# A change to a kernel

A Trainium2 kernel in raw Bass. Each change is traced through the code before it is run; then its result is given, and at the end why.

## The inputs

From the reference program:

~~~python
D_MODEL = 1024
BATCH = 1
SEQ = 512
DEPTH = 1
D_MIX = D_MODEL
HG_HEADS = 4
HG_DK = 128
HG_DV = 128
HG_WIDTH = HG_HEADS * HG_DV
HG_CHUNK = 64
SA_HEADS = 4
SA_HEAD_DIM = 64
SA_WIDTH = SA_HEADS * SA_HEAD_DIM
IDX_HEADS = 8
IDX_DIM = 32
IDX_TOPK_MAX = 256
IDX_TOPK_DIV = 4
Q_BLOCK = 128
CV_WIDTH = D_MIX - HG_WIDTH - SA_WIDTH
CV_WIDTH_FILTER = 31
D_FF = 4 * D_MODEL
N_MOD = 6
EPS = 1e-6
NEG_BIG = -1e30
TINY = 1e-30
IN_SIZES = (
    HG_HEADS * HG_DK,
    HG_HEADS * HG_DK,
    HG_WIDTH,
    HG_WIDTH,
    SA_WIDTH,
    SA_WIDTH,
    SA_WIDTH,
    IDX_HEADS * IDX_DIM,
    IDX_DIM,
    IDX_HEADS,
    2 * CV_WIDTH,
)
D_IN = sum(IN_SIZES)
DEPTH_2 = 2
N_MIXERS = 2
RMS_EPS = 1e-6
LN_EPS = 1e-5
CHUNK = 128
A_WIDTH = 2 * D_MODEL
A_GROUPS = 8
A_GROUP_DIM = A_WIDTH // A_GROUPS
B_WIDTH = 3 * D_MODEL // 2
B_HEADS = 12
B_HEAD_DIM = B_WIDTH // B_HEADS
CONV_WIDTH = 4
RG_C = 8.0
N_A_LAYERS = (DEPTH_2 + 1) // 2
N_B_LAYERS = DEPTH_2 // 2
def setup_inputs(seed=0):
    out = dict(first_inputs(seed))
    for name, value in second_inputs(seed + 1).items():
        if name != "x":
            out[name + "_2"] = value
    return out
def setup_inputs(seed=0):
    import zlib
    import numpy as np
    out = dict(_drawn_inputs(seed))
    spreads = {}
    factors = {'norm_mix_w': 4.0,
     'hg_onorm_w': 6.915,
     'cv_b': 23.832,
     'cv_ln_w': 30.001,
     'cv_ln_b': 64.0,
     'a_ln_w_2': 4.4,
     'a_ln_b_2': 8.0,
     'a_b_s_2': 3.26,
     'b_gate_a_b_2': 62.244,
     'b_gate_x_b_2': 31.39,
     'norm_mlp_w': 6.442}
    for name, (base, spread) in spreads.items():
        noise = np.random.default_rng([zlib.crc32(name.encode()), seed]).standard_normal(out[name].shape)
        drawn = base * np.exp(spread * noise) if base else spread * noise
        out[name] = __import__('jax').numpy.asarray(drawn.astype(out[name].dtype))
    for name, factor in factors.items():
        out[name] = (out[name] * factor).astype(out[name].dtype)
    return out
~~~

## The kernel

This version passes the check below. Parts that the changes do not touch are left out, as marked.

~~~python
from contextlib import ExitStack
import concourse.bass as bass
from concourse import mybir
P = 128
ALU = mybir.AluOpType
ACT = mybir.ActivationFunctionType
F32 = mybir.dt.float32
F32R = mybir.dt.float32r
I32 = mybir.dt.int32
AX_X = mybir.AxisListType.X
TOK = 512
D = 1024
# ... lines 13 to 29 left out
RING = 4
LEAD = 3
# ... lines 32 to 56 left out
STREAM = [t for k in range(KT) for t in (ADA_PE[k], ADA_DVE[k])] + [("w", u) for u in range(LEAD)]
for _u in range(N_IN + KT - LEAD):
    STREAM += [("w", _u + LEAD)] + [ADA_DVE[n] for n in ADA_AT.get(_u, ())]
# ... lines 60 to 63 left out
U_V = U_FF + 64
U_UG = U_V + 16
U_B = U_UG + 48
U_BOUT = U_B + 2 * B_HEADS
U_END = U_BOUT + 16
H_MIX, H_OMIX, H_FF, H_HID, H_SGU, H_Y, H_RG, H_YB = 0, 8, 16, 24, 56, 64, 80, 88
# ... lines 70 to 91 left out
assert all(sum(b in r for rs in ROUNDS_AT.values() for r in rs) == TOPK // 8 for b in (1, 2, 3))
PRODUCTS_AT = {5: 2, 6: 4, 7: 4, 8: 3, 9: 3, 10: 2, 11: 2, 12: 3, 13: 3, 14: 3, 15: 5, 16: 5, 17: 5, 18: 5, 19: 5, 20: 5, 21: 1}
N_PRODUCTS = CVT * (TAPS - 1)
assert sum(PRODUCTS_AT.values()) == N_PRODUCTS
# ... lines 96 to 102 left out
class Chain:
# ... lines 104 to 109 left out
    def wait(self, value=None):
# ... lines 111 to 114 left out
    def loop(self, i, start, steps, first=0):
        self.n = start + (i - first) * steps if first else start + i * steps
def build(nc, a, out):
    with ExitStack() as ctx:
# ... lines 119 to 122 left out
        banks = ctx.enter_context(nc.psum_tensor("banks", [P, 8, TOK], F32))
        xT = sb("xT", [P, KT, TOK])
        h_hi = sb("h_hi", [P, KT, TOK], F32R)
# ... lines 126 to 202 left out
        e0 = sb("e0", [P, 2, TOK], F32, sg)
# ... lines 204 to 207 left out
        e1 = sb("e1", [P, 2, TOK], F32, sg)
        e2 = sb("e2", [P, 2, TOK], F32, sg)
# ... lines 210 to 228 left out
        w_used = sem("w_used")
# ... lines 230 to 232 left out
        h_hi_made = sem("h_hi_made")
        h_ready = sem("h_ready")
# ... lines 235 to 261 left out
        ssq_zero, relu_sq, v_gelu, wsum_made = sem("ssq_zero"), sem("relu_sq"), sem("v_gelu"), sem("wsum_made")
# ... lines 263 to 267 left out
        v_copied, v_aff, v_inner, v_tanh, v_stat = sem("v_copied"), sem("v_aff"), sem("v_inner"), sem("v_tanh"), sem("v_stat")
        v_var, v_root, vh_made, mixed = sem("v_var"), sem("v_root"), sem("vh_made"), sem("mixed")
        u_sq, u_inner, u_tanh, g_sig = sem("u_sq"), sem("u_inner"), sem("u_tanh"), sem("g_sig")
        ug_made, ugp_made, y_out = sem("ug_made"), sem("ugp_made"), sem("y_out")
# ... lines 272 to 283 left out
        def hi_unit(act, u, i=0):
            d = raw_index(u)
            act.wait_ge(raw_in[d % RING], 16 * (d // RING + 1) + 16 * i)
            if u >= RING:
                act.wait_ge(w_used, u - RING + 1 + RING * i)
            src, dst = raw[:, d % RING, :], w_hi[:, u % RING, :]
            if u == 2:
                for s, t in index_parts(src, dst):
                    ins = act.activation(t, s, ACT.Copy)
                ins.then_inc(split_hi, 1)
            else:
                act.activation(dst, src, ACT.Copy).then_inc(split_hi, 1)
        def lo_unit(dve, u, i=0):
            d = raw_index(u)
            dve.wait_ge(split_hi, u + 1 + RING * i)
            src, hi, dst = raw[:, d % RING, :], w_hi[:, u % RING, :].bitcast(F32), w_lo[:, u % RING, :]
            if u == 2:
                for (s, t), (_, h) in zip(index_parts(src, dst), index_parts(src, hi)):
                    ins = dve.tensor_tensor(t, s, h, ALU.subtract)
                ins.then_inc(split_lo, 1)
            else:
                dve.tensor_tensor(dst, src, hi, ALU.subtract).then_inc(split_lo, 1)
# ... lines 306 to 313 left out
        def three(pe, dst, l_hi, l_lo, r_hi, r_lo, first, last):
            pe.matmul(dst, l_hi, r_hi, start=first, stop=False)
# ... lines 316 to 347 left out
        def _(sp):
# ... lines 349 to 385 left out
            def stream(base, count, source, gate_tiles=False):
                with sp.Fori(0, count // RING) as i:
# ... lines 388 to 394 left out
                    for s in range(2 * gate_tiles):
                        sp.wait_ge(g2_used, s + 1 + 2 * i)
                        sp.dma_start(ada2[:, s, :], a["ada_w"][0][bass.ds(i * 2 * P + s * P, P), 5 * D:6 * D])\
# ... lines 398 to 402 left out
            for half in range(2):
                stream(U_FF + 32 * half, 16,
                       lambda i, j: (rows(w1, 0, D)[:, :, bass.ds(i * 4 * P + (16 * half + j) * P, P)], P), half == 0)
                stream(U_FF + 32 * half + 16, 16,
                       lambda i, j: (rows(w2, (16 * half + 8 * (j % 2)) * P, (16 * half + 8 * (j % 2) + 8) * P)
                                     [:, :, bass.ds(i * 2 * P + (j // 2) * P, P)], P))
            wa = a["a_w_in_2"][0]
            stream(U_V, 16, lambda i, j: (rows(wa, 2 * P * j, 2 * P * (j + 1))[:, :, bass.ds(i * 512 + A_WIDTH, 512)], 512))
            wo = a["a_w_out_2"][0]
            for half in range(2):
                stream(U_UG + 24 * half, 16,
                       lambda i, j: (rows(wa, 0, D)[:, :, bass.ds(i * 2 * P + (8 * half + j // 2) * P
                                                                   + 2 * A_WIDTH * (j % 2), P)], P))
                stream(U_UG + 24 * half + 16, 8,
                       lambda i, j: (rows(wo, half * D, (half + 1) * D)[:, :, bass.ds(i * 4 * P + j * P, P)], P))
            wb = a["b_w_in_2"][0]
            stream(U_B, 2 * B_HEADS, lambda i, j: (rows(wb, 0, D)[:, :, bass.ds(i * 2 * P + (j // 2) * P + B_WIDTH * (j % 2), P)], P))
            wbo = a["b_w_out_2"][0]
            stream(U_BOUT, 16, lambda i, j: (rows(wbo, 6 * (j % 2) * P, (6 * (j % 2) + 6) * P)
                                             [:, :, bass.ds(i * 2 * P + (j // 2) * P, P)], P))
# ... lines 423 to 428 left out
        def _(pe):
# ... lines 430 to 460 left out
            def first_units(base, dst, ready, r_hi, r_lo, order=range(KT), between={}):
                for n, k in enumerate(order):
                    pe.wait_ge(h_ready, ready + n + 1)
                    for j, bank in enumerate(dst):
# ... lines 465 to 468 left out
                        if n == KT - 1:
                            last.then_inc(w_used, 1)
# ... lines 471 to 499 left out
            def in_unit(u):
                kind = W_IN_UNITS[u]
                pe.wait_ge(split_lo, u + 1)
                if kind[0] == "fm":
# ... lines 504 to 516 left out
                    for k in range(KT):
                        last = three(pe, banks[:, bank, :], unit(w_hi, u, P)[:, k, :], unit(w_lo, u, P)[:, k, :],
                                     h_hi[:, k, :], h_lo[:, k, :], k == 0, k == KT - 1)
                elif kind[0] == "tm2":
                    for t in range(TT):
                        if kind[2] == 0:
                            pe.wait_ge(evac, E_UNIT[U_HF + t])
                        for kk in range(2):
                            k = 2 * kind[2] + kk
                            last = three(pe, banks[:, HI_BANKS[t], :],
                                         h_hi[:, k, t * P:(t + 1) * P], h_lo[:, k, t * P:(t + 1) * P],
                                         unit(w_hi, u, 512)[:, kk, :], unit(w_lo, u, 512)[:, kk, :],
                                         k == 0, k == KT - 1)
                else:
                    for t in range(TT):
# ... lines 532 to 534 left out
                        for kk in range(4):
                            k = 4 * kind[2] + kk
                            l_hi, l_lo = h_hi[:, k, t * P:(t + 1) * P], h_lo[:, k, t * P:(t + 1) * P]
# ... lines 538 to 541 left out
                last.then_inc(w_used, 1)
# ... lines 543 to 741 left out
            first_units(0, (0, 1, 2), H_MIX, h_hi, h_lo)
# ... lines 743 to 745 left out
            def residual_product(i, base, units, nk, src_hi, src_lo, x0, ready=None, b0=0):
                for j in range(RING):
# ... lines 748 to 752 left out
                    for k in range(nk):
                        kk = (j % units) * nk + k
                        if ready is not None and t == 0:
                            pe.wait_ge(h_ready, ready + kk + 1)
                        last = three(pe, banks[:, b0 + t, :], unit(w_hi, u, P)[:, k, :], unit(w_lo, u, P)[:, k, :],
                                     src_hi[:, kk, :], src_lo[:, kk, :], kk == 0, kk == units * nk - 1)
                    last.then_inc(w_used, 1)
            def residual(base, count, *rest):
                with pe.Fori(0, count // RING) as i:
                    residual_product(i, base, *rest)
            first_units(U_OUT, W_OUT_BANKS[0:3], H_OMIX, h_hi, h_lo, OMIX_ORDER, {1: recurrence_means, 3: recurrence_spread})
            for j in range(3, KT):
# ... lines 765 to 768 left out
                for k in range(KT):
                    last = three(pe, banks[:, W_OUT_BANKS[j], :], unit(w_hi, u, P)[:, k, :], unit(w_lo, u, P)[:, k, :],
                                 h_hi[:, k, :], h_lo[:, k, :], k == 0, k == KT - 1)
                last.then_inc(w_used, 1)
# ... lines 773 to 780 left out
            def ff_unit(half, j, i=0):
# ... lines 782 to 784 left out
                for k in range(KT):
                    last = three(pe, banks[:, j, :], unit(w_hi, u, P)[:, k, :], unit(w_lo, u, P)[:, k, :],
                                 h_hi[:, k, :], h_lo[:, k, :], k == 0, k == KT - 1)
                last.then_inc(w_used, 1)
            for half in range(2):
                pe.wait_ge(x_new, X_FF + KT * half)
                if half == 0:
                    first_units(U_FF, (0, 1, 2), H_FF, h_hi, h_lo)
                    ff_unit(0, 3)
                with pe.Fori(1 - half, 4) as i:
# ... lines 795 to 806 left out
            def v_unit(g, j):
                u, b0 = U_V + 4 * g + j, 4 * (1 - g % 2)
                pe.wait_ge(split_lo, u + 1)
                for kk in range(2):
                    k = 2 * j + kk
                    if g == 0:
                        pe.wait_ge(h_ready, H_SGU + k + 1)
                    for t in range(TT):
                        last = three(pe, banks[:, b0 + t, :],
                                     h_hi[:, k, t * P:(t + 1) * P], h_lo[:, k, t * P:(t + 1) * P],
                                     unit(w_hi, u, 512)[:, kk, :], unit(w_lo, u, 512)[:, kk, :],
                                     k == 0, k == KT - 1)
                last.then_inc(w_used, 1)
# ... lines 820 to 853 left out
            for half in range(2):
                pe.wait_ge(x_new, X_AO + KT * half)
                def half_unit(cc, s, i):
                    u = U_UG + 24 * half + 2 * cc + s
# ... lines 858 to 862 left out
                    last.then_inc(w_used, 1)
                def mix(cc, i):
                    pe.wait_ge(vh_made, 8 * half + cc + 1 + 2 * i)
                    for t in range(TT):
                        last = pe.matmul(banks[:, 4 * (1 - cc) + 2, t * P:(t + 1) * P], vh[:, cc, t, :],
                                         wcT[:, bass.ds(i + 4 * half, 1), :].rearrange("p g t -> p (g t)"),
                                         start=True, stop=True)
                    last.then_inc(mixed, 1)
# ... lines 871 to 879 left out
                with pe.Fori(1 - half, 4) as i:
                    for cc in range(2):
                        pe.wait_ge(h_ready, H_Y + 8 * half + cc - 1 + 2 * i)
# ... lines 883 to 885 left out
                pe.wait_ge(h_ready, H_Y + 8 * half + 7)
                residual(U_UG + 24 * half + 16, KT, 1, KT, h_hi, h_lo, X_AO + KT * half, H_Y + 8 * half, 4)
# ... lines 888 to 890 left out
            def project(j, dst, read, i):
# ... lines 892 to 897 left out
                for k in range(KT):
                    last = three(pe, banks[:, dst, :], unit(w_hi, u, P)[:, k, :], unit(w_lo, u, P)[:, k, :],
                                 h_hi[:, k, :], h_lo[:, k, :], k == 0, k == KT - 1)
                last.then_inc(w_used, 1)
# ... lines 902 to 908 left out
            first_units(U_B, (0, 1, 4), H_RG, h_hi, h_lo)
            pe.wait_ge(split_lo, U_B + 4)
            for k in range(KT):
                last = three(pe, banks[:, 5, :], unit(w_hi, U_B + 3, P)[:, k, :], unit(w_lo, U_B + 3, P)[:, k, :],
                             h_hi[:, k, :], h_lo[:, k, :], k == 0, k == KT - 1)
            last.then_inc(w_used, 1)
            gates(0, 4, 0)
            gates(1, 6, 0)
            with pe.Fori(1, B_HEADS // 2) as i:
# ... lines 918 to 925 left out
            pe.wait_ge(h_ready, H_YB + B_HEADS - 2)
# ... lines 927 to 933 left out
            part(0, 0, 0, 6).then_inc(w_used, 1)
            part(2, 1, 0, 6)
            part(1, 0, 0, 4)
            pe.wait_ge(h_ready, H_YB + B_HEADS)
            part(1, 0, 4, 6).then_inc(w_used, 1)
            pe.wait_ge(split_lo, U_BOUT + 4)
            part(3, 1, 0, 1).then_inc(w_used, 1)
            part(3, 1, 1, 6).then_inc(w_used, 1)
            with pe.Fori(1, 4) as i:
# ... lines 943 to 963 left out
        def _(act):
            chain = Chain(act, s_act)
            def plain_wait():
                act.wait_ge(consts, 1)
# ... lines 968 to 970 left out
            act.activation(c_act[:, :], cT[:, :], ACT.Sigmoid).then_inc(c_sig, 1)
            for m in range(KT):
# ... lines 973 to 975 left out
                act.activation(sqb[:, m % 2, :], banks[:, m % 4, :], ACT.Square).then_inc(sq_made, 1)
                act.activation(xT[:, m, :], banks[:, m % 4, :], ACT.Copy).then_inc(x_new, 1)
# ... lines 978 to 984 left out
            def shifted(n0, shift):
                for k in range(KT):
                    act.wait_ge(h_scaled, n0 + k + 1)
                    if shift is None:
                        act.activation(h_hi[:, k, :], sqb[:, k % 2, :], ACT.Copy).then_inc(h_hi_made, 1)
                    else:
                        act.activation(h_hi[:, k, :], sqb[:, k % 2, :], ACT.Identity,
                                       bias=mod[:, shift + k:shift + k + 1]).then_inc(h_hi_made, 1)
            act.wait_ge(par_turned, 1)
            act.activation(par[:, :], banks[:, 4, 0:P_TILES * P], ACT.Copy).then_inc(par_ready, 1)
# ... lines 995 to 998 left out
            act.activation(row1[0:1, :].rearrange("p (b n) -> p b n", b=2), banks[0:1, 5:7, :], ACT.Copy)\
               .then_inc(rows_read, 1)
            for u in range(LEAD):
                hi_unit(act, u)
            act.wait_ge(mod_ready, 2)
            shifted(0, 0)
            def read_out(u):
# ... lines 1006 to 1009 left out
                act.wait_ge(w_used, u + 1)
                if kind[0] == "tm4":
                    for n, bank in enumerate(SV_BANKS):
                        act.activation(sv[:, 2 * n:2 * n + 2, :].rearrange("p t n -> p (t n)"), banks[:, bank, :], ACT.Copy)\
                           .then_inc(evac, 1)
                    return
                if kind[0] == "tm2":
                    for t, bank in enumerate(HI_BANKS):
                        act.activation(hv[:, t, :], banks[:, bank, :], ACT.Copy).then_inc(evac, 1)
                    return
                out_ = banks[:, UNIT_BANK[u], :]
                if kind[0] == "ikw":
                    act.activation(ikT[0:3 * IDX_D, :], banks[0:3 * IDX_D, UNIT_BANK[u], :], ACT.Copy)
                    act.activation(ikT[3 * IDX_D:, :], banks[0:IDX_D, UNIT_BANK[u], :], ACT.Copy)
                    act.activation(iwT, banks[3 * IDX_D:, UNIT_BANK[u], :], ACT.Copy,
                                   scale=float(IDX_HEADS * IDX_D) ** -0.5).then_inc(evac, 1)
                elif c in (C_IQ, C_IQ + P):
                    act.activation(iqT[:, (c - C_IQ) // P, :], out_, ACT.Copy).then_inc(evac, 1)
                elif c in (C_SQ, C_SQ + P):
                    act.activation(sqT[:, (c - C_SQ) // P, :], out_, ACT.Copy, scale=float(SA_D) ** -0.5).then_inc(evac, 1)
                elif c in (C_SK, C_SK + P):
                    act.activation(skT[:, (c - C_SK) // P, :], out_, ACT.Copy).then_inc(evac, 1)
                elif c >= C_CU:
                    m, gate = (c - C_CU) % CV // P, (c - C_CU) // CV
                    if gate:
                        act.activation(cacc[:, m, :], out_, ACT.Sigmoid).then_inc(evac, 1)
                    else:
                        act.activation(hpad[:, m, TAPS - 1:], out_, ACT.Copy).then_inc(evac, 1)
                elif c < C_HF:
                    h = c // P
                    chain.step(act.activation(hq[:, h, :], out_, ACT.Copy, scale=float(HG_D) ** -0.5))
                    act.activation(hk[:, h, :], out_, ACT.Sigmoid).then_inc(evac, 1)
                elif c < C_HI:
                    h = (c - C_HF) // P
                    act.wait_ge(score_added, 3 * IDX_HEADS)
                    chain.step(act.activation(hf[:, h, :], out_, ACT.Sigmoid))
                    act.wait_ge(q_made, h + 1)
                    act.activation(hk[:, h, :], out_, ACT.Sigmoid, scale=-1.0).then_inc(evac, 1)
                else:
# ... lines 1049 to 1052 left out
                    act.activation(sqb[:, h % 2, :], out_, ACT.Tanh, scale=0.5).then_inc(g_tanh, 1)
# ... lines 1054 to 1062 left out
            def product(n):
# ... lines 1064 to 1070 left out
                act.activation(weighted_tap(n), hpad[:, m, k:k + TOK], ACT.Copy, scale=pcol("cv_w", CVT * k + m))\
# ... lines 1072 to 1079 left out
            def read_turned(b):
# ... lines 1081 to 1083 left out
                if b == 0:
                    act.activation(pT[:, :, 0:P], banks[:, 6, :].rearrange("p (h n) -> p h n", n=P), ACT.Copy)\
                       .then_inc(pt_read, 1)
                elif b == 1:
                    act.activation(pT[:, :, P:3 * P], banks[:, 4:6, :].rearrange("p b (h n) -> p (b h) n", n=2 * P), ACT.Copy)\
                       .then_inc(pt_read, 1)
                else:
                    n = P * (b + 1)
                    act.activation(pT[:, 0:2, 0:n], banks[:, 4:6, 0:n], ACT.Copy)
                    act.activation(pT[:, 2:4, 0:n], banks[:, 6:8, 0:n], ACT.Copy).then_inc(pt_read, 1)
            def read_first_o():
                act.wait_ge(pv_made, 2)
                act.activation(omix[:, 4:6, 0:2 * P].rearrange("p k (b n) -> p k b n", b=2),
                               banks[:, 2, :].rearrange("p (b k n) -> p k b n", b=2, k=2), ACT.Copy).then_inc(ob_made, 2)
            def read_o(b):
                act.wait_ge(pv_made, b + 1)
                act.activation(omix[:, 4:6, b * P:(b + 1) * P],
                               banks[:, 2, 0:2 * P].rearrange("p (k n) -> p k n", n=P), ACT.Copy).then_inc(ob_made, 1)
            def place_near():
                act.wait_ge(far_zero, 1)
                act.wait_ge(lev_read, N_NEAR)
                for r0 in range(0, P, BLOCK):
                    r = slice(r0, r0 + BLOCK)
                    act.activation(hA[r, :, :, r].rearrange("p h c i -> p (h c) i"), near[r, :, :], ACT.Copy)
            def read_level(l):
                b = LEVELS[l - 1]
                act.wait_ge(lev_made, l + 1)
                for j0 in range(0, P, 2 * b):
                    r, c = slice(j0, j0 + b), slice(j0 + b, j0 + 2 * b)
                    ins = act.activation(hA[r, :, :, c].rearrange("p h c i -> p (h c) i"),
                                         banks[r, 4:8, :].rearrange("p h (c i) -> p (h c) i", i=P)[:, :, c], ACT.Copy)
                ins.then_inc(lev_read, 1)
            def read_keys(c):
# ... lines 1117 to 1119 left out
                act.activation(hKT[:, c % 2, :, :], banks[:, (3, 7, 3)[c], :].rearrange("p (h k) -> p h k", h=HG_HEADS), ACT.Copy)\
                   .then_inc(kt_made, 1)
            def square_out(h):
                act.wait_ge(o_made, h + 1)
                act.activation(hq[:, h, :], banks[:, OUT_BANKS[h], :], ACT.Square).then_inc(osq_made, 1)
            def omix_hi(n):
# ... lines 1126 to 1132 left out
                act.activation(h_hi[:, k, :], omix[:, k, :], ACT.Copy).then_inc(h_hi_made, 1)
            def follow(u):
                if u == U_CU:
                    act.wait_ge(iw_turned, 1)
                    act.activation(iw[:, :, :], banks[:, 2, 0:TT * IDX_D].rearrange("p (t n) -> p t n", t=TT)
                                   [:, :, IDX_D - IDX_HEADS:], ACT.Copy).then_inc(iw_made, 1)
# ... lines 1139 to 1144 left out
                if u == U_ATT:
                    for m in range(CVT):
                        act.wait_ge(cen_made, m + 1)
                        act.activation(hpad[:, m, 0:TOK], cacc[:, m, :], ACT.Square).then_inc(csq_made, 1)
# ... lines 1149 to 1162 left out
                if u == U_ATT + 5:
# ... lines 1164 to 1168 left out
                    hi_unit(act, U_OUT + LEAD)
# ... lines 1170 to 1172 left out
            def lead(u):
# ... lines 1174 to 1178 left out
                if u == U_ATT + 4:
                    for m in range(CVT):
                        act.wait_ge(cn_made, m + 1)
                        chain.link(act.activation(hpad[:, m, 0:TOK], cacc[:, m, :], ACT.Tanh, bias=clb[:, m:m + 1], scale=0.5))
# ... lines 1183 to 1187 left out
            for u in range(N_IN):
                hi_unit(act, u + LEAD)
# ... lines 1190 to 1202 left out
            def residual(base, count, units, x0, q0=None, leads=True, scaled=False):
                def turn(i, lead):
                    for j in range(RING):
                        if lead or j + LEAD < RING:
                            hi_unit(act, base + j + LEAD, i)
                        if (j + 1) % units == 0 and q0 is not None:
# ... lines 1209 to 1211 left out
                            x = xT[:, bass.ds(i * per + t, 1), :].rearrange("p a n -> p (a n)")
                            plain_wait()
                            act.activation(sqb[:, t % 2, :], x, ACT.Square).then_inc(sq_made, 1)
                            if scaled:
                                w = par[:, bass.ds(i * per + (PCOL["final_norm_w"] + t), 1)]
                                act.wait_ge(sq2_added, t + 1 + per * i)
                                plain_wait()
                                act.activation(relu[:, t % 2, :], x, ACT.Square, scale=w).then_inc(sq1_made, 1)
                                plain_wait()
                                act.activation(h_hi[:, bass.ds(i * per + t, 1), :].rearrange("p a n -> p (a n)"), x, ACT.Copy,
                                               scale=scale4[:, bass.ds(i * per + t, 1)]).then_inc(h_hi_made, 1)
                if leads:
                    with act.Fori(0, count // RING) as i:
                        turn(i, True)
                else:
                    with act.Fori(0, count // RING - 1) as i:
                        turn(i, True)
                    turn(count // RING - 1, False)
            for j in range(KT):
                if j:
                    hi_unit(act, U_OUT + j + LEAD)
                act.wait_ge(x_new, X_OUT + j + 1)
                act.wait_ge(sq_added, Q_OUT + j - 1)
                act.activation(sqb[:, j % 2, :], xT[:, j, :], ACT.Square).then_inc(sq_made, 1)
# ... lines 1236 to 1240 left out
            for half in range(2):
                with act.Fori(0, 4) as i:
                    for j in range(RING):
                        u = U_FF + 32 * half + j
                        n = 16 * half + j
                        hi_unit(act, u + LEAD, i)
                        act.wait_ge(w_used, u + 1 + RING * i)
                        act.wait_ge(h_ready, H_HID + n - 1 + RING * i)
                        act.activation(relu[:, j % 2, :], banks[:, j, :], ACT.Relu).then_inc(evac, 1)
                        act.wait_ge(evac, E_FF + n + 1 + RING * i)
                        plain_wait()
                        act.activation(hid_hi[:, bass.ds(i * RING + j, 1), :].rearrange("p a n -> p (a n)"),
                                       relu[:, j % 2, :], ACT.Square).then_inc(h_hi_made, 1)
                if half == 1:
                    act.wait_ge(ws_turned, 1)
                    act.activation(wcT[:, :, :].rearrange("p (b g) t -> p b (g t)", b=2), banks[:, 4:6, :], ACT.Copy)\
# ... lines 1257 to 1259 left out
                chain.link(act.activation(junk[:, :], eps_c[:, 0:1], ACT.Sqrt))
                act.wait_ge(mean2_made, 1)
                act.activation(rs1[:, :], banks[:, 3, 0:TT], ACT.Sqrt, bias=eps_c[:, 0:1]).then_inc(root_made, 1)
                act.activation(rs[:, :], rs[:, :], ACT.Sqrt, bias=eps_c[:, 2:3]).then_inc(root_made, 1)
            def v_spread():
                act.wait_ge(spread_made, 3)
                act.activation(rstd[:, :], banks[:, 0, :], ACT.Copy).then_inc(spread_read, 1)
                act.activation(e2[:, 0, :], banks[:, 1, :], ACT.Copy).then_inc(spread_read, 1)
            for g in range(4):
                for j in range(4):
                    hi_unit(act, U_V + 4 * g + j + LEAD)
                    if g == 0 and j == 0:
                        v_roots()
                    if g == 0 and j == 2:
                        v_spread()
                for k in V_NORMS[g]:
                    act.wait_ge(h_scaled, S_SGU + k + 1)
                    act.activation(n_hi[:, k, :], sqb[:, k % 2, :], ACT.Copy).then_inc(n_hi_made, 1)
                act.wait_ge(w_used, U_V + 4 * g + 4)
                for t in range(TT + 1):
                    n, bank = 4 * g + t, 4 * (1 - g % 2) + t
                    if t < TT:
                        act.activation(vt[:, t, 512 * g:512 * (g + 1)], banks[:, bank, :], ACT.Copy, scale=rs[:, t:t + 1])\
                           .then_inc(v_copied, 1)
                        act.wait_ge(v_stat, V0 + n - 1)
                        act.activation(e0[:, t % 2, :], banks[:, bank, :], ACT.Square, scale=rs[:, t:t + 1]).then_inc(evac, 1)
# ... lines 1286 to 1310 stand in the diff
            act.wait_ge(sp_abs, 1)
            act.activation(spt[:, 1, :], spt[:, 0, :], ACT.Exp, scale=-1.0).then_inc(sp_exp, 1)
            act.wait_ge(pad_zero, 1)
            act.wait_ge(sp_ready, 1)
            def read_x(cc, i):
                act.wait_ge(w_used, U_B + 2 * cc + 1 + RING * i)
                act.activation(xbp[:, cc, B_TAPS:], banks[:, 4 * cc, :], ACT.Copy).then_inc(evac, 1)
            def read_gates(cc, i):
                act.wait_ge(gates_made, cc + 1 + 2 * i)
                plain_wait()
                act.activation(t_r[:, cc, :], banks[:, 4 * cc + 2, :], ACT.Sigmoid,
                               bias=par[:, bass.ds(i * 2 + (PCOL["b_gate_a_b_2"] + cc), 1)]).then_inc(evac, 1)
                plain_wait()
                act.activation(t_i[:, cc, :], banks[:, 4 * cc + 3, :], ACT.Sigmoid,
                               bias=par[:, bass.ds(i * 2 + (PCOL["b_gate_x_b_2"] + cc), 1)]).then_inc(evac, 1)
            def read_g(cc, i):
                act.wait_ge(w_used, U_B + 2 * cc + 2 + RING * i)
                act.activation(t_sg[:, cc, :], banks[:, 4 * cc + 1, :], ACT.Sigmoid).then_inc(g_sig, 1)
            def decay_curves(i):
                for cc in range(2):
                    act.wait_ge(evac, E_RG + (4, 6)[cc] + 6 * i)
                    plain_wait()
                    act.activation(t_a[:, cc, :], t_r[:, cc, :], ACT.Exp,
                                   scale=spt[:, 1, bass.ds(i * 2 + cc, 1)]).then_inc(ra_made, 1)
                for cc in range(2):
                    act.wait_ge(ra_made, cc + 1 + 2 * i)
                    plain_wait()
                    act.activation(t_r[:, cc, :], t_r[:, cc, :], ACT.Tanh,
                                   scale=spt[:, 4, bass.ds(i * 2 + cc, 1)]).then_inc(rt_made, 1)
# ... lines 1340 to 1342 left out
            def yb_high(cc, i):
                act.wait_ge(yb_out, cc + 1 + 2 * i)
                plain_wait()
                act.activation(yb_hi[:, bass.ds(i * 2 + cc, 1), :].rearrange("p a n -> p (a n)"), t_b[:, cc, :],
                               ACT.Copy).then_inc(h_hi_made, 1)
            def turn(i, before):
                hi_unit(act, U_B + LEAD, i)
# ... lines 1350 to 1352 left out
                hi_unit(act, U_B + 1 + LEAD, i)
                hi_unit(act, U_B + 2 + LEAD, i)
# ... lines 1355 to 1360 left out
                hi_unit(act, U_B + 3 + LEAD, i)
# ... lines 1362 to 1364 left out
            with act.Fori(1, B_HEADS // 2) as i:
# ... lines 1366 to 1374 left out
            for t in range(TT):
                act.wait_ge(fin_turned, 1)
                act.activation(y_tok[:, t, 0:512], banks[:, 2 + t, :], ACT.Copy, scale=rs[:, t:t + 1]).then_inc(y_made, 1)
        @block.vector
        def _(dve):
# ... lines 1380 to 1427 left out
            def normalised(n, r0, scale, shift):
# ... lines 1429 to 1434 left out
                def low(k):
                    dve.wait_ge(h_hi_made, r0 + k + 1)
                    t, hi = sqb[:, k % 2, :], h_hi[:, k, :].bitcast(F32)
# ... lines 1438 to 1442 left out
                    ins.then_inc(h_ready, 1)
                if shift is not None:
                    dve.wait_ge(mod_ready, 2 if n == 1 else 5)
                for k in range(KT):
                    if k >= 2:
                        dve.wait_ge(h_ready, r0 + k - 1)
# ... lines 1449 to 1452 left out
                    if n == 1 and k < LEAD:
                        lo_unit(dve, k)
# ... lines 1455 to 1589 left out
            def omix_lo(n):
                k = OMIX_ORDER[n]
                dve.wait_ge(h_hi_made, H_OMIX + n + 1)
                dve.tensor_tensor(h_lo[:, k, :], omix[:, k, :], h_hi[:, k, :].bitcast(F32), ALU.subtract).then_inc(h_ready, 1)
# ... lines 1594 to 1598 left out
            def slot(u):
                lo_unit(dve, u + LEAD)
# ... lines 1601 to 1653 left out
            lo_unit(dve, U_OUT + LEAD)
# ... lines 1655 to 1665 left out
            def residual(base, count, units, x0, q0=None, gate=None, leads=True, scaled=False, last=False, b0=0):
                per = RING // units
                def turn(i, lead):
                    for j in range(RING):
                        if lead or j + LEAD < RING:
                            lo_unit(dve, base + j + LEAD, i)
                        if (j + 1) % units == 0:
                            t = j // units
                            dve.wait_ge(w_used, base + j + 1 + RING * i)
                            x = xT[:, bass.ds(i * per + t, 1), :].rearrange("p a n -> p (a n)")
                            if gate is None:
                                ins = dve.tensor_tensor(x, x, banks[:, b0 + t, :], ALU.add)
                            else:
                                ins = dve.scalar_tensor_tensor(x, banks[:, b0 + t, :], mod[:, bass.ds(i * per + (gate + t), 1)],
# ... lines 1680 to 1685 left out
                            if last:
                                w = par[:, bass.ds(i * per + (PCOL["norm_f_w_2"] + t), 1)]
                                dve.wait_ge(x_new, x0 + t + 1 + per * i)
                                dve.tensor_scalar(x, x, w, None, ALU.mult).then_inc(fin_scaled, 1)
                            if scaled:
# ... lines 1691 to 1694 left out
                                k = bass.ds(i * per + t, 1)
                                dve.wait_ge(h_hi_made, H_SGU + t + 1 + per * i)
                                dve.scalar_tensor_tensor(h_lo[:, k, :].rearrange("p a n -> p (a n)"), x, scale4[:, k],
                                                         h_hi[:, k, :].rearrange("p a n -> p (a n)").bitcast(F32),
                                                         ALU.mult, ALU.subtract).then_inc(h_ready, 1)
                if leads:
                    with dve.Fori(0, count // RING) as i:
                        turn(i, True)
                else:
                    with dve.Fori(0, count // RING - 1) as i:
# ... lines 1705 to 1707 left out
            for j in range(KT):
                if j:
                    lo_unit(dve, U_OUT + j + LEAD)
                for n in ADA_AT.get(N_IN + j, ()):
                    ada_tile(n)
                dve.wait_ge(w_used, U_OUT + j + 1)
# ... lines 1714 to 1728 left out
            for half in range(2):
                with dve.Fori(0, 4) as i:
                    for j in range(RING):
                        n = 16 * half + j
                        lo_unit(dve, U_FF + 32 * half + j + LEAD, i)
                        dve.wait_ge(evac, E_FF + n + 1 + RING * i)
                        dve.wait_ge(h_ready, H_HID + n - 1 + RING * i)
                        dve.tensor_tensor(relu2[:, j % 2, :], relu[:, j % 2, :], relu[:, j % 2, :], ALU.mult)\
                           .then_inc(relu_sq, 1)
                        if half == 0 and j % 2:
# ... lines 1739 to 1741 left out
                            dve.scalar_tensor_tensor(acc2[:, :], ada2[:, s, :], c_act[:, bass.ds(i * 2 + s, 1)], acc2[:, :],
                                                     ALU.mult, ALU.add).then_inc(g2_used, 1)
                        dve.wait_ge(relu_sq, n + 1 + RING * i)
                        dve.wait_ge(h_hi_made, H_HID + n + 1 + RING * i)
                        dve.tensor_tensor(hid_lo[:, bass.ds(i * RING + j, 1), :].rearrange("p a n -> p (a n)"),
                                          relu2[:, j % 2, :],
                                          hid_hi[:, bass.ds(i * RING + j, 1), :].rearrange("p a n -> p (a n)").bitcast(F32),
                                          ALU.subtract).then_inc(h_ready, 1)
# ... lines 1750 to 1771 left out
            def v_norms(ks):
# ... lines 1773 to 1777 left out
                for k in ks:
# ... lines 1779 to 1785 left out
                    dve.scalar_tensor_tensor(xT[:, k, :], xT[:, k, :], pcol("final_norm_w", k), e2[:, 0, :], ALU.mult, ALU.mult)\
                       .then_inc(x_new, 1)
                low(ks[-1])
            for g in range(4):
                for j in range(4):
                    lo_unit(dve, U_V + 4 * g + j + LEAD)
                    if g == 0 and j == 0:
                        v_roots()
                    if g == 0 and j == 1:
                        mask_sums()
                if V_NORMS[g]:
                    v_norms(V_NORMS[g])
                for t in range(TT + 1):
                    if t < TT:
                        n = 4 * g + t
                        e, v = e0[:, t % 2, :], vt[:, t, 512 * g:512 * (g + 1)]
                        dve.wait_ge(evac, E_V + n + 1)
                        dve.wait_ge(v_copied, n + 1)
                        dve.tensor_scalar(e, e, GELU_C * GELU_A, GELU_C, ALU.mult, ALU.add).then_inc(v_aff, 1)
                        dve.wait_ge(v_aff, n + 1)
                        dve.tensor_tensor(e, e, v, ALU.mult).then_inc(v_inner, 1)
                    if t:
                        n = 4 * g + t - 1
                        e, v = e0[:, (t - 1) % 2, :], vt[:, t - 1, 512 * g:512 * (g + 1)]
                        dve.wait_ge(v_tanh, n + 1)
                        dve.scalar_tensor_tensor(v, e, 1.0, v, ALU.add, ALU.mult).then_inc(v_gelu, 1)
                        dve.wait_ge(v_gelu, n + 1)
                        dve.bn_stats(vst[:, t - 1, g, :], v).then_inc(v_stat, 1)
# ... lines 1814 to 1819 stand in the diff
                for t in range(TT):
                    ins = dve.tensor_scalar(vh[:, cc, t, :], vt[:, t, bass.ds(i * 2 * P + c * P, P)],
                                            vmv[:, t, 0:1], vrs[:, t:t + 1], ALU.subtract, ALU.mult)
                ins.then_inc(vh_made, 1)
# ... lines 1824 to 1833 stand in the diff
                    dve.wait_ge(u_aff, c + 1 + 2 * i)
                    dve.tensor_tensor(e, e, banks[:, 4 * (1 - cc), :], ALU.mult).then_inc(u_inner, 1)
                    dve.scalar_tensor_tensor(eb[:, cc, :], wsum[:, bass.ds(i + 4 * half, 1), :].rearrange("p g t -> p (g t)"),
                                             par[:, bass.ds(i * 2 + (PCOL["a_ln_b_2"] + c), 1)],
                                             bsp[:, bass.ds(i + 4 * half, 1), :].rearrange("p g t -> p (g t)"),
                                             ALU.mult, ALU.add).then_inc(eb_made, 1)
                    lo_unit(dve, u + 1 + LEAD, i)
                    dve.wait_ge(u_tanh, c + 1 + 2 * i)
                    dve.scalar_tensor_tensor(e, e, 1.0, banks[:, 4 * (1 - cc), :], ALU.add, ALU.mult).then_inc(u_gelu, 1)
                    dve.wait_ge(g_sig, c + 1 + 2 * i)
                    dve.tensor_tensor(e1[:, cc, :], e1[:, cc, :], banks[:, 4 * (1 - cc) + 1, :], ALU.mult).then_inc(ug_made, 1)
                    dve.wait_ge(mixed, c + 1 + 2 * i)
                    dve.wait_ge(eb_made, c + 1 + 2 * i)
                    dve.scalar_tensor_tensor(e2[:, cc, :].rearrange("p (n t) -> p n t", t=P),
                                             banks[:, 4 * (1 - cc) + 2, :].rearrange("p (n t) -> p n t", t=P),
                                             lnw2[:, bass.ds(i * 2 + c, 1)],
                                             eb[:, cc, :].unsqueeze(1).broadcast_to([P, TT, P]),
                                             ALU.mult, ALU.add).then_inc(s_mixed, 1)
                    dve.wait_ge(s_mixed, c + 1 + 2 * i)
                    dve.wait_ge(ugp_made, c + 1 + 2 * i)
                    dve.tensor_tensor(e2[:, cc, :], e2[:, cc, :], e, ALU.mult).then_inc(y_out, 1)
                    dve.wait_ge(y_out, c + 1 + 2 * i)
                    dve.wait_ge(h_hi_made, H_Y + c + 1 + 2 * i)
                    k = bass.ds(i * 2 + cc, 1)
# ... lines 1858 to 1871 stand in the diff
            dve.wait_ge(x_new, X_BO)
            chain.link(dve.tensor_scalar(m_, lam, -1.0, 0.0, ALU.mult, ALU.max))
            chain.link(dve.tensor_scalar(s_, lam, 0.0, None, ALU.max))
            dve.tensor_tensor(s_, s_, m_, ALU.add).then_inc(sp_abs, 1)
            normalised(5, H_RG, lambda k: pcol("norm_w_2", KT + k), None)
            new_sum(5)
            dve.memset(xbp[:, :, 0:B_TAPS], 0.0).then_inc(pad_zero, 1)
            dve.wait_ge(sp_exp, 1)
            chain.link(dve.tensor_scalar(s_, e_, 2.0, None, ALU.add))
            chain.link(dve.reciprocal(s_, s_))
            chain.link(dve.tensor_tensor(s_, s_, e_, ALU.mult))
            chain.link(dve.tensor_tensor(q_, s_, s_, ALU.mult))
            chain.link(dve.tensor_scalar(o_, q_, 1.0 / 17, None, ALU.mult))
            for k in (15, 13, 11, 9, 7, 5, 3):
                chain.link(dve.scalar_tensor_tensor(o_, o_, 1.0 / k, q_, ALU.add, ALU.mult))
            chain.link(dve.scalar_tensor_tensor(o_, o_, 1.0, s_, ALU.add, ALU.mult))
            chain.link(dve.scalar_tensor_tensor(o_, o_, 2.0, m_, ALU.mult, ALU.add))
            chain.link(dve.tensor_scalar(e_, o_, -RG_C, None, ALU.mult))
            dve.tensor_scalar(o_, o_, RG_C / 2, None, ALU.mult).then_inc(sp_ready, 1)
            def conv(cc, i, first=False):
                dve.wait_ge(evac, E_RG + cc + 1 + 6 * i)
                if not first:
                    dve.wait_ge(gates_made, cc - 1 + 2 * i)
                    dve.wait_ge(ix_made, cc - 1 + 2 * i)
                for k in range(B_TAPS):
                    src = xbp[:, cc, 1 + k:1 + k + TOK]
                    w = par[:, bass.ds(i * 2 + (PCOL["b_conv_w_2"] + B_HEADS * k + cc), 1)]
                    if k == 0:
                        ins = dve.tensor_scalar(xc[:, cc, :], src, w, par[:, bass.ds(i * 2 + (PCOL["b_conv_b_2"] + cc), 1)],
# ... lines 1901 to 1926 left out
            def gated(cc, i):
                dve.wait_ge(evac, E_RG + (4, 6)[cc] + 6 * i)
                dve.tensor_tensor(t_i[:, cc, :], t_i[:, cc, :], xc[:, cc, :], ALU.mult).then_inc(ix_made, 1)
                dve.wait_ge(g_sig, 2 * KT + cc + 1 + 2 * i)
                dve.tensor_tensor(t_g[:, cc, :], t_sg[:, cc, :], banks[:, 4 * cc + 1, :], ALU.mult).then_inc(gg_made, 1)
            def yb_low(cc, i):
                dve.wait_ge(h_hi_made, H_YB + cc + 1 + 2 * i)
                k = bass.ds(i * 2 + cc, 1)
                dve.tensor_tensor(yb_lo[:, k, :].rearrange("p a n -> p (a n)"), t_b[:, cc, :],
                                  yb_hi[:, k, :].rearrange("p a n -> p (a n)").bitcast(F32),
                                  ALU.subtract).then_inc(h_ready, 1)
            def turn(i, before):
                lo_unit(dve, U_B + LEAD, i)
# ... lines 1940 to 1942 left out
                lo_unit(dve, U_B + 1 + LEAD, i)
                lo_unit(dve, U_B + 2 + LEAD, i)
# ... lines 1945 to 1950 left out
                lo_unit(dve, U_B + 3 + LEAD, i)
                gated(1, i)
            turn(0, None)
            with dve.Fori(1, B_HEADS // 2) as i:
# ... lines 1955 to 1968 left out
        def _(pool):
# ... lines 1970 to 2053 left out
            for half in range(2):
                with pool.Fori(0, 4) as i:
                    for cc in range(2):
# ... lines 2057 to 2059 left out
                        pool.tensor_tensor(e0[:, cc, :], e0[:, cc, :], e1[:, cc, :], ALU.mult).then_inc(ugp_made, 1)
            pool.wait_ge(x_new, X_BO)
            def load_gates(cc, i):
                for n, name in enumerate(("b_gate_a_w_2", "b_gate_x_w_2")):
                    w = a[name][0][bass.ds(i * 2 + cc, 1), :, :].rearrange("h i j -> (h i) j")
# ... lines 2065 to 2067 left out
            with pool.Fori(0, B_HEADS // 2 - 1) as i:
# ... lines 2069 to 2090 left out
~~~

## The check

Each version is built for the chip and then run in the instruction-level simulator with its race detector on. The run must end, and the outputs must be finite and agree with the reference within bounds. A version can fail by a data race, a semaphore race, a deadlock, NaN or inf, wrong values, a read of memory that it has not written, or a refusal by the build. The simulator fills memory that was never written with NaN and refuses most reads of bytes that still belong to an earlier tile.

## Change 1, to the kernel above

~~~diff
--- before.py
+++ after.py
@@ -1286,25 +1286,37 @@
                     if t:
                         act.wait_ge(v_inner, n)
                         act.activation(e0[:, (t - 1) % 2, :], e0[:, (t - 1) % 2, :], ACT.Tanh).then_inc(v_tanh, 1)
+            def u_square(cc, i, half):
+                c = 8 * half + cc
+                act.wait_ge(w_used, U_UG + 24 * half + 2 * cc + 1 + RING * i)
+                act.wait_ge(h_ready, H_Y + c - 1 + 2 * i)
+                act.activation(e0[:, cc, :], banks[:, 4 * (1 - cc), :], ACT.Square).then_inc(u_sq, 1)
+            hi_unit(act, U_UG + LEAD)
+            act.wait_ge(v_gelu, 15)
+            u_square(0, 0, 0)
             act.wait_ge(v_var, TT)
             act.activation(vrs[:, :], vmv[:, :, 1], ACT.Sqrt, bias=eps_c[:, 1:2]).then_inc(v_root, 1)
             for half in range(2):
-                with act.Fori(0, 4) as i:
+                def chunk(cc, i, first=False):
+                    u, c = U_UG + 24 * half + 2 * cc, 8 * half + cc
+                    if not first:
+                        hi_unit(act, u + LEAD, i)
+                        u_square(cc, i, half)
+                    act.wait_ge(u_inner, c + 1 + 2 * i)
+                    act.activation(e0[:, cc, :], e0[:, cc, :], ACT.Tanh).then_inc(u_tanh, 1)
+                    hi_unit(act, u + 1 + LEAD, i)
+                    act.wait_ge(w_used, u + 2 + RING * i)
+                    act.activation(e1[:, cc, :], banks[:, 4 * (1 - cc) + 1, :], ACT.Sigmoid).then_inc(g_sig, 1)
+                    act.wait_ge(y_out, c + 1 + 2 * i)
+                    plain_wait()
+                    act.activation(h_hi[:, bass.ds(i * 2 + cc, 1), :].rearrange("p a n -> p (a n)"), e2[:, cc, :],
+                                   ACT.Copy).then_inc(h_hi_made, 1)
+                if half == 0:
+                    chunk(0, 0, True)
+                    chunk(1, 0)
+                with act.Fori(1 - half, 4) as i:
                     for cc in range(2):
-                        u, c = U_UG + 24 * half + 2 * cc, 8 * half + cc
-                        hi_unit(act, u + LEAD, i)
-                        act.wait_ge(w_used, u + 1 + RING * i)
-                        act.wait_ge(h_ready, H_Y + c - 1 + 2 * i)
-                        act.activation(e0[:, cc, :], banks[:, 4 * (1 - cc), :], ACT.Square).then_inc(u_sq, 1)
-                        act.wait_ge(u_inner, c + 1 + 2 * i)
-                        act.activation(e0[:, cc, :], e0[:, cc, :], ACT.Tanh).then_inc(u_tanh, 1)
-                        hi_unit(act, u + 1 + LEAD, i)
-                        act.wait_ge(w_used, u + 2 + RING * i)
-                        act.activation(e1[:, cc, :], banks[:, 4 * (1 - cc) + 1, :], ACT.Sigmoid).then_inc(g_sig, 1)
-                        act.wait_ge(y_out, c + 1 + 2 * i)
-                        plain_wait()
-                        act.activation(h_hi[:, bass.ds(i * 2 + cc, 1), :].rearrange("p a n -> p (a n)"), e2[:, cc, :],
-                                       ACT.Copy).then_inc(h_hi_made, 1)
+                        chunk(cc, i)
                 residual(U_UG + 24 * half + 16, KT, 1, X_AO + KT * half, Q_AO if half else None)
             root(5)
             shifted(S_RG, None)
@@ -1814,6 +1826,7 @@
             dve.wait_ge(v_stat, V0 + 16)
             for t in range(TT):
                 dve.bn_aggr(vmv[:, t, :], vst[:, t, :, :].rearrange("p a n -> p (a n)")).then_inc(v_var, 1)
+            lo_unit(dve, U_UG + LEAD)
             dve.wait_ge(v_root, 1)
             chain.link(dve.reciprocal(vrs[:, :], vrs[:, :]))
             def values(cc, c, i):
@@ -1824,10 +1837,14 @@
             values(0, 0, 0)
             values(1, 1, 0)
             for half in range(2):
-                def chunk(cc, i, ahead):
+                def chunk(cc, i, first, ahead):
                     u, c = U_UG + 24 * half + 2 * cc, 8 * half + cc
                     dve.wait_ge(h_ready, H_Y + c - 1 + 2 * i)
-                    lo_unit(dve, u + LEAD, i)
+                    if not first:
+                        lo_unit(dve, u + LEAD, i)
+                        if ahead:
+                            dve.wait_ge(mixed, c + 2 * i)
+                            values(1 - cc, c + 1, i)
                     e = e0[:, cc, :]
                     dve.wait_ge(u_sq, c + 1 + 2 * i)
                     dve.tensor_scalar(e, e, GELU_C * GELU_A, GELU_C, ALU.mult, ALU.add).then_inc(u_aff, 1)
@@ -1858,14 +1875,15 @@
                     dve.tensor_tensor(h_lo[:, k, :].rearrange("p a n -> p (a n)"), e2[:, cc, :],
                                       h_hi[:, k, :].rearrange("p a n -> p (a n)").bitcast(F32),
                                       ALU.subtract).then_inc(h_ready, 1)
-                    if ahead:
-                        values(cc, c + 2, i)
-                with dve.Fori(0, 4 - half) as i:
+                if half == 0:
+                    chunk(0, 0, True, True)
+                    chunk(1, 0, False, True)
+                with dve.Fori(1 - half, 4 - half) as i:
                     for cc in range(2):
-                        chunk(cc, i, True)
+                        chunk(cc, i, False, True)
                 if half == 1:
-                    for cc in range(2):
-                        chunk(cc, 3, False)
+                    chunk(0, 3, False, True)
+                    chunk(1, 3, False, False)
                 residual(U_UG + 24 * half + 16, KT, 1, X_AO + KT * half, Q_AO if half else None, b0=4)
             lam = pcol("b_lambda_2", 0, B_HEADS)
             s_, e_, m_, q_, o_ = (spt[:, k, :] for k in range(5))
~~~

### Trace

1. The diff, hunk by hunk.
 - ACT: a new `u_square(cc, i, half)` holds the Square of bank `4 * (1 - cc)` into `e0[:, cc, :]`, with its `w_used` and `h_ready` waits and its `u_sq` increment.
 - ACT: `hi_unit(act, U_UG + LEAD)`, `act.wait_ge(v_gelu, 15)` and `u_square(0, 0, 0)` now stand before the `v_var` wait and the Sqrt into `vrs`.
 - ACT: the loop body becomes `chunk`; chunks 0 and 1 of half 0 are peeled, and the loop is `Fori(1 - half, 4)`.
 - DVE: `lo_unit(dve, U_UG + LEAD)` moves before the `v_root` wait.
 - DVE: `values` moves from the end of a chunk, for C+2, to its start, for C+1, under `mixed`. Buffer `vh`, semaphore `vh_made`.
 - DVE: half 0 peels two chunks, the loop is `Fori(1 - half, 4 - half)`, and half 1 keeps a peeled tail.

2. Does the early Square overwrite `e0[:, 0, :]` while the v phase still uses it? In the last group, g = 3, t = 0..3 gives n = 12..15, with slot `t % 2`. Slot 0 is last used by n = 14. Its chain is the ACT Square, the DVE affine and inner product, the ACT Tanh (`v_tanh` 15), then DVE `scalar_tensor_tensor(v, e, 1.0, v, ...).then_inc(v_gelu, 1)`. One increment per n makes n = 14 the 15th. Following `bn_stats` reads `v`, not `e`. The value 15 therefore covers the last reader of slot 0, while n = 15 works in slot 1.

3. Slot 1 of `e0` is next written by `u_square(1, 0, 0)` in `chunk(1, 0)`. On ACT's queue that stands after `act.wait_ge(v_var, TT)`. DVE issues `bn_aggr` only after `dve.wait_ge(v_stat, V0 + 16)`, and each `bn_stats` follows a wait for its own `v_gelu`, up to 16. The `v_gelu` read of slot 1 is thus complete. This one closes through the retained `v_var` wait.

4. Is the bank read early? `u_square(0, 0, 0)` reads bank 4 after `w_used >= U_UG + 1`, which unit U_UG raises. The v group g = 3 uses `4 * (1 - 1)` = banks 0 to 3, so bank 4 last belonged to g = 2, read by ACT itself earlier. PE's guards before writing bank 4 are in lines left out, but PE is not changed. PE may meanwhile write bank 5, a different bank, which the Trainium skill's PSUM page describes as running clean. The `h_ready` wait is H_Y - 1 = 63, and the SGU inputs have raised it to 64.

5. Can the early Square deadlock? ACT waits for unit U_UG before giving `v_root`, and `vh_made` depends on `v_root`. Unit U_UG needs `split_lo >= U_UG + 1`. The v loop's `lo_unit(dve, U_V + 4 * g + j + LEAD)` reaches U_V + 15 + 3 = U_UG + 2, so units U_UG to U_UG + 2 are already split. The normalised input comes from `n_hi`, made inside the v loop, and its low part is made by `v_norms` there. Banks are released by increments that ACT has already issued. PE's peeled start is left out; a cycle would need PE to run `mix` before its first u unit, which no printed line does. `v_gelu` 15 needs only `v_tanh` 15, issued earlier on ACT.

6. Hoisted weight units. ACT's `hi_unit(U_UG + 3)` waits `w_used >= U_UG`, and the last v group already waited `U_V + 16` = U_UG. DVE's `lo_unit(U_UG + 3)` waits `split_hi >= U_UG + 4`, which ACT raises before its `v_gelu` and Square waits; that ACT instruction needs nothing from the later DVE instructions. Slot `(U_UG + 3) % RING` of `w_lo` was last read by unit U_UG - 1, complete by that same `w_used` wait. ACT's order then is +3, +4 in chunk 0, +5, +6 in chunk 1; DVE's is the same. With i = 1, `u + LEAD` is +3 + 4 = +7, so no unit is skipped or done twice.

7. The `values` indices, with C = c + 2i. Upfront: 0 into slot 0, 1 into slot 1. C = 0 is `first`, so nothing is made. C = 1: wait `mixed >= 1`, then `values(0, 2, 0)` reads columns 256 to 383, chunk 2, into slot 0. C = 2 (cc = 0, i = 1): wait `mixed >= 2`, `values(1, 1, 1)` reads 256 + 128 = chunk 3 into slot 1. C = 7 (cc = 1, i = 3): `values(0, 2, 3)` is 768 + 256 = chunk 8. Half 1, C = 8: `values(1, 9, 0)` is chunk 9. The loop's last, C = 13 (c = 9, i = 2): `values(0, 10, 2)` is 512 + 1280 = chunk 14. `chunk(0, 3, False, True)` makes 6 + 9 = chunk 15, and `chunk(1, 3, False, False)` makes none. That is 16 in order.

8. Is `vh[:, 1 - cc]` free when rewritten? Its former content is chunk C - 1, read by `mix`, whose last matmul does `then_inc(mixed, 1)`. `mixed >= C` means mixes 0 to C - 1 are done. TensorE matmuls complete in program order, per the Trainium skill's TensorE page, so the increment on the last of four covers all four reads. No race there.

9. Does one chunk less of lead stall PE? `mix(C)` needs `vh_made >= C + 1`, made at the start of DVE chunk C - 1. That needs `h_ready` for chunk C - 3, `mixed >= C - 1`, and `lo_unit` of unit 2C + 1, whose `hi_unit` needs `w_used` through unit 2C - 3, in chunk C - 2. All lie ahead of `mix(C)` on PE. At the half boundary `mix(8)` needs 9, made in chunk 7, so PE and DVE stay acyclic through the residual.

10. Remaining reuse. `u_square` at C waits `h_ready >= H_Y + C - 1`, chunk C - 2 complete, which follows `y_out` and the pool's `ugp_made` read of `e0` and `e1`. `e1` is written after that on the same queue. Counts of `u_sq`, `u_tanh`, `g_sig`, and `h_hi_made` stay one per chunk, sixteen in all; `Fori(1, 4)` plus two peeled makes eight in half 0, `Fori(0, 4)` eight in half 1. On DVE, 2 + 6 and 6 + 2. `vrs` is still Sqrt, `v_root`, reciprocal through `chain.link`. Integer `i` is legal in the same helpers, as `values(0, 0, 0)` and `chunk(cc, 3, ...)` used it.

11. No fault is found. The riskiest new access is the Square into `e0[:, 0, :]` ahead of the v statistics, closed by `act.wait_ge(v_gelu, 15)`; the next is the moved `vh` write, closed by `dve.wait_ge(mixed, c + 2 * i)`. The residual doubt is PE's unprinted peeled start. The forecast is that the version passes.

Verdict before the run: it passes the check (chance of passing: 91 in 100).

### Result

The version passed the check. It also gave the right result on a Trainium2 chip.

## Why change 1 passed

A near version failed with a data race:

~~~text
RaceCondition: Single-core race (core 0)
WRITE(e0) without proper synchronization with prior op READ(e0) which is DVE instruction #693, but this WRITE is only synchronized with DVE instructions through #692.
Prior Instruction I-8066 : DVE TensorScalarPtr wait:S[v_tanh]>=15 out=[dt.float32@vt_set+5632:[[8192, 128], [1, 512]]] in=[dt.float32@e0_set:[[1024, 128], [1, 512]], 1, dt.float32@vt_set+5632:[[8192, 128], [1, 512]]] op0=AluOpType.add reverse0=False op1=AluOpType.mult reverse1=False apply_transpose=False is_tensor_scalar_addr=False is_scalar_tensor_tensor=True is_tensor_tensor_scan=False negate_second_output=False  update:S[v_gelu]++1
[cut]
~~~

From that version to this one:

~~~diff
--- before.py
+++ after.py
@@ -1293,4 +1293,5 @@
                 act.activation(e0[:, cc, :], banks[:, 4 * (1 - cc), :], ACT.Square).then_inc(u_sq, 1)
             hi_unit(act, U_UG + LEAD)
+            act.wait_ge(v_gelu, 15)
             u_square(0, 0, 0)
             act.wait_ge(v_var, TT)
~~~

The place most likely to break is the hoisted Square, `u_square(0, 0, 0)`, which writes `e0[:, 0, :]` before ACT's `act.wait_ge(v_var, TT)`. In the last v group, slot `t % 2` = 0 is last used by n = 14. Its last reader is DVE's `scalar_tensor_tensor(v, e, 1.0, v, ALU.add, ALU.mult).then_inc(v_gelu, 1)`, the 15th increment of `v_gelu`. `act.wait_ge(v_gelu, 15)` orders the write behind exactly that read.

The near version lacks only this line. Its message names the pair: a write of `e0` against DVE #693, which waits `v_tanh` >= 15, reads `e0_set` and updates `v_gelu`. ACT was ordered only through #692. The printed output offset 5632 is 2 * 2048 + 3 * 512, that is t = 2, g = 3, so n = 14.

In the kernel before the change the Square stood behind the `v_var` wait. DVE reaches `bn_aggr` only after `dve.wait_ge(v_stat, V0 + 16)`, and each `bn_stats` follows its own `v_gelu` wait, so the read was covered. The hoist removed that cover, and the new wait restores it for slot 0.

The rule comes from the message and the code: a write must be ordered by a semaphore after another engine's last read of the same bytes.

The trace in hindsight. The forecast was right. Step 2 decided it, and the near run's message confirms its count of 15 and its reader, n = 14. Step 3 rightly leaves slot 1 to the `v_var` wait.

No step's conclusion is false, but the premise of step 9, "one chunk less of lead", is overstated: the values of chunk K were made at the end of DVE chunk K - 2 and are now made at the start of chunk K - 1, so within a half they come later only by that chunk's `h_ready` wait, its `lo_unit` and the `mixed` wait. Recounted: the last `lo_unit` of the v loop is U_V + 18 = U_UG + 2; `values` covers chunks 0 to 15 once each.

Steps 4, 5 and 9 rest partly on PE's left-out guards and start; step 10 on the left-out pool waits. The result settles those doubts for this version: no deadlock and no race in the simulator, and a right result on the chip.

To carry over. When an engine's write into a reused buffer slot is moved above a wait, find the slot's last reader on the other engine and check that some wait still ahead of the write counts that reader's own increment, that of a later compute instruction of the reader's engine, or that of an instruction issued behind a wait for either, as the `v_var` wait does for slot 1.
